# A change to a kernel

A Trainium2 kernel in raw Bass. Each change is traced through the code before it is run; then its result is given, and at the end why.

## The inputs

From the reference program:

~~~python
D_MODEL = 1024
BATCH = 1
SEQ = 256
DEPTH = 2
CHUNK = 64
D_PLE = 256
N_EVEN = (DEPTH + 1) // 2
N_ODD = DEPTH // 2
D_FF = 2816
A_HEADS = 8
A_KV_HEADS = 2
A_GROUP = A_HEADS // A_KV_HEADS
A_HEAD_DIM = 64
A_WIDTH = A_HEADS * A_HEAD_DIM
A_KV_WIDTH = A_KV_HEADS * A_HEAD_DIM
A_WINDOW = 128
A_PREV_CHUNKS = A_WINDOW // CHUNK
B_WIDTH = 512
B_BLOCKS = 8
B_BLOCK = B_WIDTH // B_BLOCKS
B_CONV = 4
RG_C = 8.0
AB_PROJ = A_WIDTH + 2 * A_KV_WIDTH + 2 * B_WIDTH
C_HEADS = 8
C_HEAD_DIM = 128
C_WIDTH = C_HEADS * C_HEAD_DIM
C_CONV = 4
C_PROJ = 4 * C_WIDTH + 2 * C_HEADS
DN_ALPHA = (2.0 * DEPTH) ** 0.25
DN_BETA = (8.0 * DEPTH) ** -0.25
LN_EPS = 1e-5
NORM_EPS = 1e-6
NEG = -1e30
GRID_W = 64
CTX_LEN = 256
HEAD_DIM = 64
A_GROUP_2 = A_HEADS // A_KV_HEADS
B_HEADS = 8
NA_ROWS = 8
NA_COLS = 16
Q_BLOCK = 128
ROPE_THETA = 10000.0
MLA_HEADS = 16
MLA_Q_LORA = 768
MLA_KV_LORA = 256
MLA_NOPE_DIM = 64
MLA_ROPE_DIM = 32
MLA_V_DIM = 64
CONV_WIDTH = 3
N_MOD = 6
EPS = 1e-6
def setup_inputs(seed=0):
    out = dict(first_inputs(seed))
    for name, value in second_inputs(seed + 1).items():
        if name != "x":
            out[name + "_2"] = value
    return out
def setup_inputs(seed=0):
    import zlib
    import numpy as np
    out = dict(_drawn_inputs(seed))
    spreads = {}
    factors = {'ple_bg': 8.0,
     'a_sinks': 8.0,
     'b_conv_b': 5.25,
     'b_ba': 8.0,
     'b_bx': 8.0,
     'c_norm_g': 8.0,
     'ctx_2': 5.83,
     'l0_q_gain_2': 8.0,
     'l0_k_gain_2': 8.0,
     'l0_rpb_2': 27.446,
     'l0_ln1_b_2': 2.795,
     'l0_conv_b_2': 8.0,
     'l0_ln2_b_2': 2.795,
     'l1_cq_gain_2': 8.0,
     'l1_ckv_gain_2': 8.0,
     'l1_w_uq_2': 5.629,
     'l1_ln1_b_2': 2.929,
     'l1_conv_b_2': 36.611,
     'l1_ln2_b_2': 2.867}
    for name, (base, spread) in spreads.items():
        noise = np.random.default_rng([zlib.crc32(name.encode()), seed]).standard_normal(out[name].shape)
        drawn = base * np.exp(spread * noise) if base else spread * noise
        out[name] = jnp.asarray(drawn.astype(out[name].dtype))
    for name, factor in factors.items():
        out[name] = (out[name] * factor).astype(out[name].dtype)
    return out
~~~

## The kernel

This version passes the check below. Parts that the changes do not touch are left out, as marked.

~~~python
from contextlib import ExitStack
import numpy as np
import concourse.bass as bass
from concourse import mybir
F32 = mybir.dt.float32
F32R = mybir.dt.float32r
ACT = mybir.ActivationFunctionType
ALU = mybir.AluOpType
AX = mybir.AxisListType
P = 128
D = 1024
KC = D // P
T = 256
# ... lines 14 to 82 left out
TILE0 = {}
# ... lines 84 to 86 left out
def _plan():
    raw = ffn = proj = 0
    for name, count in SECTIONS:
        n0 = len(LOADS)
        if name == "l0_ffn":
            FIRST["l0"], TILE0["l0"] = n0, len(TILES)
            t0, load = len(TILES), n0
            for k in range(NPAIR):
                slots, down = [load, load + 1], load + 2
                LOADS.extend(ROW[name] + r for r in (2 * k, 2 * k + 1, 2 * NPAIR + k, 3 * NPAIR + k))
                FREED.extend(("wl", t0 + 5 * k + 3 + j) for j in range(2))
# ... lines 98 to 107 left out
            for j in range(2):
                for k in range(NPAIR):
                    if k % 2 == 0:
                        LOADS.append(ROW[name] + 4 * NPAIR + k // 2)
                        FREED.append(("wl", t0 + (5 + j) * NPAIR + min(k + 1, NPAIR - 1) + 1))
# ... lines 113 to 120 left out
        if count == 3 * NPAIR:
            key, at = FFNS[ffn], []
            FIRST[key], TILE0[key] = n0, len(TILES)
            for j in range(count):
                at.append(len(LOADS))
                LOADS.append(ROW[name] + j)
                FREED.append(("wl", TILE0[key] + 6 * (j // 3) + (2, 5, 6)[j % 3]))
# ... lines 128 to 138 left out
        if j0 == 0:
            FIRST[name] = n0
            TILE0[name], RAW0[name] = len(TILES), raw
        for j in range(j0, j0 + count):
            AT[name, j] = n0 + j - j0
            LOADS.append(ROW[name] + j)
            if j in SPLIT.get(name, ()):
# ... lines 146 to 149 left out
                FREED.append(("wl", len(TILES)))
            elif name in ("alibi", "rpb"):
# ... lines 152 to 155 left out
    first, last, both = TILE0["c_k"], TILE0["c_out"] + 8, TILE0["l0"]
    turn = {"ffn1_1": 0, "ffn2_1": 4, "l1": 0}
    gate = TILE0["ple_g_1"]
    for i in range(len(TILES)):
        name = max((k for k in reversed(TILE0) if TILE0[k] <= i), key=TILE0.get)
        if name == "ple_g_1":
            BUF.append((4, 5, 2, 3, 4, 5, 0, 1)[i - gate])
        elif first <= i < last:
            BUF.append((i - first) % 4)
        elif both <= i < both + 7 * NPAIR:
            BUF.append((i - both) % 4)
        else:
            BUF.append((i - TILE0[name] + turn[name]) % NB if name in turn else i % NB)
        PREV.append(max((j for j in range(i) if BUF[j] == BUF[i]), default=None))
NB = 6
_plan()
LNS = ["ffn1_0", "ab", "ffn2_0", "ffn1_1", "c", "ffn2_1", "l0_1x", "l0_1c", "l0_2x", "l0_2c", "l1_1", "l1_2"]
Z0 = {"ffn1_0": 0, "ab": 8, "ffn2_0": 16, "ffn1_1": 24, "c": 32, "ffn2_1": 40, "l0_1x": 48, "l0_1c": 56, "l0_2": 64,
      "l1_1": 80, "l1_2": 88}
# ... lines 175 to 180 stand in the diff
CENTRED = LNS[6:10]
LN_GB = {name: (f"ln_g{k // 3}{k % 3}", f"ln_b{k // 3}{k % 3}") for k, name in enumerate(LNS[0:6])}
LN_COLS = ["l0_1", "l0_2", "l1_1"]
X_MADE = ["ffn1_0", "ffn1_1"]
# ... lines 185 to 190 left out
XSPLITS = ["ffn1_0", "ab", "ab2", "ffn2_0", "ple0", "ffn1_1", "c", "c2", "ffn2_1", "ple1", "l0_x", "l0_c", "l1"]
# ... lines 192 to 200 left out
    def at(self, name):
        return self.sem, self.names.index(name) + 1
    def end(self):
        return self.sem, len(self.names)
def build_program(nc, wstream, params, consts, xin, cin, pin, wab, crow, out):
    with ExitStack() as top:
# ... lines 207 to 209 left out
        def put(name, shape, dtype=F32, over=None):
            size = 4 * int(np.prod(shape))
            if over is None:
                at = place[0]
                place[0] += -(-size // 32) * 32
                assert place[0] <= nc.sbuf_usable_end, (name, place[0], nc.sbuf_usable_end)
            else:
                base, off = over
                at, room = spots[base]
                assert off + size <= room, (name, off, size, room)
                at += off
            spots[name] = (at, size)
            return nc.alloc_sbuf_tensor_at(name, [P] + list(shape), dtype, offset=at)
        spots = {}
        ring = put("ring", [RING, SLOT])
        XH = put("XH", [8192])
        X, H = put("X", [2, KC, T], over=("XH", 0)), put("H", [2, KC, T], over=("XH", 16384))
        xc = put("xc", [2, KC, 2, T], F32R, ("XH", 0))
        xc_whole = put("xc_whole", [2, KC, 2, T], over=("XH", 0))
        Z = put("Z", [2, KC, T])
        big = put("big", [17408])
        wh = put("wh", [NB, KC, P], F32R, ("big", 0))
        wl = put("wl", [NB, KC, P], F32R, ("big", 24576))
        xs = put("xs", [KC, 2, T], F32R, ("big", 49152))
# ... lines 234 to 253 left out
        ada_out = put("ada_out", [D], over=("free", 0))
        ps = top.enter_context(nc.psum_tensor("ps", [P, 8, 512], F32))
        def const(name):
            return CN[:, CCOL[name]:CCOL[name] + dict(CONSTS)[name]]
        def pcol(name, i=0, n=1):
            return PV[:, PCOL[name] + i:PCOL[name] + i + n]
        ident, mean, ones = const("ident"), const("mean"), const("ones")
        xs2 = put("xs2", [KC, 2, T], F32R, ("XH", 16384))
        flat = lambda buf, k: buf[:, 2 * k:2 * k + 2, :].rearrange("p a n -> p (a n)")
        row = lambda b: ps[:, b, 0:T]
        four = lambda b: ps[:, b, :].rearrange("p (u n) -> p u n", u=4)
        in_params, in_x0, in_consts, in_p, in_ctx, in_wab, out_done = (
            sem(n) for n in ("in_params", "in_x_first", "in_consts", "in_p", "in_ctx", "in_wab", "out_done"))
        in_x = [in_x0] + [sem(f"in_x_pair{q}") for q in (1, 2, 3)]
        slot_loaded = [sem(f"slot_loaded{i}") for i in range(RING)]
# ... lines 269 to 272 left out
        x_high, x_low = sem("x_high_done"), sem("x_low_done")
# ... lines 274 to 295 left out
        signal = {"wl": low_part, "pj": proj_done, "gu": gate_up_done, "dn": down_done, "ada": ada_done,
# ... lines 297 to 314 left out
        def parts_of(i):
            hi, lo = (fwh, fwl) if TILE0["l0"] <= i < TILE0["l1"] else (wh, wl)
            return hi[:, BUF[i], :, :], lo[:, BUF[i], :, :]
        def act_high(i):
            act.wait_ge(*loaded(TILES[i][0]))
            if PREV[i] is not None:
                name, value = TAKEN[PREV[i]]
                act.wait_ge(signal[name], value)
            act.activation(parts_of(i)[0], tile_of(i), ACT.Copy).then_inc(high_part, 1)
        def dve_low(i):
            hi, lo = parts_of(i)
            dve.wait_ge(high_part, i + 1)
            dve.tensor_tensor(lo, tile_of(i), hi.bitcast(F32), ALU.subtract).then_inc(low_part, 1)
        def act_high_half(i, h):
# ... lines 329 to 333 left out
            act.activation(parts_of(i)[0][:, c, :], tile_of(i)[:, c, :], ACT.Copy).then_inc(high_part if h else first_high, 1)
        def dve_low_half(i, h):
# ... lines 336 to 338 left out
            dve.tensor_tensor(lo[:, c, :], tile_of(i)[:, c, :], hi[:, c, :].bitcast(F32),
                              ALU.subtract).then_inc(low_part if h else first_low, 1)
        def act_xhigh(src):
            for c in range(0, KC, 2):
                act.activation(xs[:, c:c + 2, 0, :], src[:, c:c + 2, :], ACT.Copy).then_inc(x_high, 1)
        def dve_xlow(name, src):
            k = 4 * XSPLITS.index(name)
            for q in range(4):
                c = slice(2 * q, 2 * q + 2)
                dve.wait_ge(x_high, k + q + 1)
                dve.tensor_tensor(xs[:, c, 1, :], src[:, c, :], xs[:, c, 0, :].bitcast(F32),
                                  ALU.subtract).then_inc(x_low, 1)
        def x_split(name):
            return x_low, 4 * (XSPLITS.index(name) + 1)
        def pe_tile(i, b, parts=None):
            w = BUF[i]
            pe.wait_ge(low_part, i + 1)
            for c in range(KC):
                if parts is not None and c % 2 == 0:
                    pe.wait_ge(x_low, parts + c // 2 + 1)
                pe.matmul(row(b), wh[:, w, c, :], xs[:, c, 0, :], start=(c == 0), stop=False)
                pe.matmul(row(b), wl[:, w, c, :], xs[:, c, 0, :], start=False, stop=False)
                mm = pe.matmul(row(b), wh[:, w, c, :], xs[:, c, 1, :], start=False, stop=(c == KC - 1))
            mm.then_inc(proj_done, 1)
        def pe_two_tiles(i, b, b2, parts):
            pe.wait_ge(low_part, i + 2)
            for c in range(KC):
                if c % 2 == 0:
                    pe.wait_ge(x_low, parts + c // 2 + 1)
                for k, bank in enumerate((b, b2)):
                    w = BUF[i + k]
                    pe.matmul(row(bank), wh[:, w, c, :], xs[:, c, 0, :], start=(c == 0), stop=False)
                    pe.matmul(row(bank), wl[:, w, c, :], xs[:, c, 0, :], start=False, stop=False)
                    mm = pe.matmul(row(bank), wh[:, w, c, :], xs[:, c, 1, :], start=False, stop=(c == KC - 1))
                    if c == KC - 1:
                        mm.then_inc(proj_done, 1)
        def x_parts(name):
            return 4 * XSPLITS.index(name)
        def tile_done(i):
            name, value = TAKEN[i]
# ... lines 379 to 381 left out
        def act_cond_silu(j, load):
            act.wait_ge(in_cond[j], 16 * load)
            act.activation(cond[j][:, :], cond[j][:, :], ACT.Silu).then_inc(cond_ready[j], 1)
# ... lines 385 to 422 left out
        def ln_half(name):
            return LN_HALF.get(name, 0)
        def ln_banks(name):
            return LN_BANKS.get(name, (4, 5))
# ... lines 427 to 433 left out
        def x_target(name, part, c):
            if name in ("l0_1x", "l0_1c"):
                return xc[:, ln_half(name), c, part, :]
            return xs[:, c, part, :]
# ... lines 438 to 445 left out
        def pe_mean(name):
            for q in range(4):
                pe.wait_ge(*paired(name, q))
                mm = pe.matmul(row(ln_banks(name)[0]), mean, ln_scratch(name)[0][:, q, :], start=(q == 0), stop=(q == 3))
            mm.then_inc(mean_done, 1)
        def pe_variance(name):
            for q in range(4):
                pe.wait_ge(squares_paired, 4 * CENTRED.index(name) + q + 1)
                mm = pe.matmul(row(ln_banks(name)[1]), mean, ln_scratch(name)[1][:, 2 * q, :], start=(q == 0),
                               stop=(q == 3))
            mm.then_inc(var_done, 1)
        def pe_moments(name):
            i, (sums, sq) = LNS.index(name), ln_scratch(name)
            for q in range(4):
                pe.wait_ge(*paired(name, q))
                mm = pe.matmul(row(4), mean, sums[:, q, :], start=(q == 0), stop=(q == 3))
# ... lines 462 to 494 left out
        def dve_centre(name, q):
# ... lines 496 to 498 left out
            dve.tensor_tensor(z, z, spread(row(ln_banks(name)[0])), ALU.subtract).then_inc(centred, 1)
# ... lines 500 to 511 left out
        def dve_less_mean(name, q):
            dve.wait_ge(squared, 4 * LNS.index(name) + q + 1)
            z = z_pair(name, q)
            dve.tensor_tensor(z, z, spread(row(4)), ALU.subtract).then_inc(less_mean, 1)
# ... lines 516 to 523 left out
        def dve_low_of_gained(name, q):
            dve.wait_ge(x_high, x_parts(X_AFTER[name]) + q + 1)
# ... lines 526 to 529 left out
            low.then_inc(x_low, 1)
# ... lines 531 to 534 left out
        def dve_modulated_low(name, q):
# ... lines 536 to 541 left out
            dve.wait_ge(x_high, x_parts(X_AFTER[name]) + q + 1)
            dve.wait_ge(low_whole, 8 * k + 2 * q + 2)
            c = slice(2 * q, 2 * q + 2)
            dve.tensor_tensor(x_target(name, 1, c), x_whole(name, c), x_target(name, 0, c).bitcast(F32),
                              ALU.subtract).then_inc(x_low, 1)
# ... lines 547 to 566 left out
        def dve_moments(name):
# ... lines 568 to 573 left out
            dve.tensor_tensor(lnv[:, 0:T], row(5), rstd[:, 0:T], ALU.subtract).then_inc(var_ready, 1)
# ... lines 575 to 604 left out
        def act_factor(name):
            i, eps = LNS.index(name), int(LNS.index(name) >= 6)
            if name in CENTRED:
                act.wait_ge(var_done, i + 1)
                act.activation(lnv[:, 0:T], row(ln_banks(name)[1]), ACT.Ln, bias=ln_eps[:, eps:eps + 1]).then_inc(ln_done, 1)
# ... lines 610 to 614 left out
        def act_x_high(name, c):
# ... lines 616 to 622 left out
            if c % 2:
                h.then_inc(x_high, 1)
        def act_layer_norm(name):
            act.preload_act_table_set("natural_log_exp_and_others")
            act_moments(name)
            act_factor(name)
            for c in range(KC):
                act_x_high(name, c)
        def act_moments(name):
# ... lines 632 to 634 left out
            act.activation(rstd[:, 0:T], row(4), ACT.Square).then_inc(square_of_mean, 1)
        def x_normed(name):
            return x_done, 8 * (X_MADE.index(name) + 1)
        def act_scale(name, halves=slice(0, 1)):
            if name in X_AFTER.values():
                act.wait_ge(x_high, x_parts(name) + 4)
            act.activation(Z[:, halves, :, :], X[:, halves, :, :], ACT.Copy, scale=ALPHA).then_inc(z_scaled, 1)
        def act_residual_of_gained(name, c0, c1):
            act.wait_ge(*x_split(name))
            act.wait_ge(x_high, x_parts(name) + 4)
# ... lines 645 to 649 left out
        def act_residual(name, c0=0, c1=KC):
            n, j = LN_COLS.index(name[0:4]), ln_half(name)
            if name in X_AFTER:
                act.wait_ge(*x_split(X_AFTER[name]))
                act.wait_ge(x_high, x_parts(X_AFTER[name]) + 4)
# ... lines 655 to 672 left out
        def pe_ffn(f, name):
# ... lines 674 to 686 left out
            def gate_up_first():
# ... lines 688 to 691 left out
                for c in range(KC):
                    if f == 0 and c == 4:
                        pe.wait_ge(low_part, 2)
                    if c % 2 == 0:
                        pe.wait_ge(x_low, x_parts(name) + c // 2 + 1)
# ... lines 697 to 716 left out
        def act_ffn(f, name, src, conv=None, ahead=0, after=()):
# ... lines 718 to 720 left out
            else:
                for q in range(4):
                    c = slice(2 * q, 2 * q + 2)
                    act.wait_ge(in_x[q], 16)
                    act.activation(xs[:, c, 0, :], src[:, c, :], ACT.Copy).then_inc(x_high, 1)
# ... lines 726 to 732 left out
            def hidden(t):
                n, k, gate = NT * f + t, t % 4, ps[:, 4 + t % 4, 0:T]
                act.wait_ge(gate_up_done, n + 1)
                if conv is None:
                    act.activation(sg[:, k, :], gate, ACT.Silu).then_inc(silu_done, 1)
                else:
# ... lines 739 to 742 left out
                    act.activation(sg[:, k, :], cg[:, k, :], ACT.Silu).then_inc(silu_done, 1)
                act.wait_ge(hidden_done, n + 1)
                act.activation(hh[:, t % 2, :], hT[:, k, :], ACT.Copy).then_inc(hidden_high, 1)
# ... lines 746 to 775 left out
        def dve_ffn(f, name, src, coef, conv=None, ahead=0, after=(), beside=None):
            i0 = TILE0[name]
            if f == 0:
                for q in range(4):
                    c = slice(2 * q, 2 * q + 2)
                    dve.wait_ge(x_high, q + 1)
                    dve.tensor_tensor(xs[:, c, 1, :], src[:, c, :], xs[:, c, 0, :].bitcast(F32), ALU.subtract).then_inc(x_low, 1)
# ... lines 783 to 785 left out
            def hidden(t):
# ... lines 787 to 799 left out
                dve.tensor_tensor(hl[:, t % 2, :], hT[:, k, :], hh[:, t % 2, :].bitcast(F32),
                                  ALU.subtract).then_inc(hidden_low, 1)
# ... lines 802 to 828 left out
        def pe_raw_tiles(section, first, n_tiles, kc, rhs, N, bank, per_slot=2, M=P):
# ... lines 830 to 938 left out
        def act_attention(*parts, beside=()):
            steps, base = att_steps(parts)
            n = len(steps)
            for i in range(n + 3):
                j = i - 2
                if 0 <= j < n:
                    if j >= 2:
                        act.wait_ge(valued, base + j - 1)
                    for h in range(2):
                        act.wait_ge(transposed, 2 * (base + j) + h + 1)
                        act.activation(steps[j][0]["pt"][j % 2][:, 512 * h:512 * h + 512], ps[:, 4 + h, :],
                                       ACT.Copy).then_inc(p_copied, 1)
# ... lines 951 to 1007 left out
        def pe_mixer_ab():
            t0 = TILE0["ab_in"]
            def bank(u):
# ... lines 1011 to 1033 left out
            for n in range(KC):
                i, c = TILE0["ab_out"] + n, (n + 4) % KC
                pe.wait_ge(x_low, 4 * XSPLITS.index("ab2") + n // 2 + 1)
# ... lines 1037 to 1047 left out
        def act_mixer_ab():
# ... lines 1049 to 1053 left out
            for t in range(12):
# ... lines 1055 to 1061 left out
                if t >= 8:
                    act.wait_ge(*tile_done(t0 + t))
                    act.activation(ab_q[:, t - 8, :], row(t % 4), ACT.Copy, scale=0.125).then_inc(ab_out_a, 1)
# ... lines 1065 to 1079 left out
            act.activation(ab_k[:, :], row(0), ACT.Copy).then_inc(ab_out_a, 1)
# ... lines 1081 to 1083 left out
            for tt in range(2):
                act.wait_ge(*raw_tile("ab_in", 1 + tt))
                act.activation(ab_v[:, tt, :], ps[:, 1 + tt, 0:P], ACT.Copy).then_inc(ab_out_a, 1)
            def y_high(q):
                c = slice(2 * q, 2 * q + 2)
                act.activation(xs[:, c, 0, :], ab_y[:, c, :], ACT.Copy).then_inc(x_high, 1)
# ... lines 1090 to 1105 left out
        def dve_mixer_ab():
# ... lines 1107 to 1127 left out
            for t in range(12):
# ... lines 1129 to 1134 left out
                if t < 8:
                    dve.wait_ge(*tile_done(t0 + t))
                    dst = ab_bx[:, t, 3:T + 3] if t < 4 else ab_bg[:, t - 4, :]
                    dve.tensor_copy(dst, row(t % 4)).then_inc(ab_out_v, 1)
# ... lines 1139 to 1170 left out
            def y_low(n, q):
                c = slice(2 * q, 2 * q + 2)
                dve.wait_ge(x_high, k + n + 1)
                dve.tensor_tensor(xs[:, c, 1, :], ab_y[:, c, :], xs[:, c, 0, :].bitcast(F32),
                                  ALU.subtract).then_inc(x_low, 1)
# ... lines 1176 to 1195 left out
        def dve_add_branch(section, name, t, coef, half=0):
            if t == 0:
                dve.wait_ge(z_scaled, ZIN[{"l0_1x": "even", "l0_1c": "even", "l1_1": "odd"}.get(name, name)])
            if section in SPLIT:
                dve.wait_ge(*tile_done(TILE0[section] + t))
# ... lines 1201 to 1203 left out
            dve.scalar_tensor_tensor(z, row(t % 4), coef, z, ALU.mult, ALU.add).then_inc(z_done, 1)
# ... lines 1205 to 1219 left out
        def act_ple_proj(i, part):
            for k in (2 * part, 2 * part + 1):
                act.wait_ge(*raw_tile(f"ple_p_{i}", 2 * k + 1))
                act.activation(flat(ple_pp, k), ps[:, (6, 7, 0, 1)[k], :], ACT.Copy, scale=0.5).then_inc(ple_proj, 1)
# ... lines 1224 to 1230 left out
        def act_ple(i):
            t0 = TILE0[f"ple_g_{i}"]
            def x_high_of_pair(q):
                c = slice(2 * q, 2 * q + 2)
                act.wait_ge(x_ple, 2 * q + 2)
                act.activation(xs2[:, c, 0, :], X[:, 0, c, :], ACT.Copy).then_inc(x_high, 1)
# ... lines 1237 to 1261 left out
        def dve_ple(i):
            t0 = TILE0[f"ple_g_{i}"]
            def x_low_of_pair(q):
                c = slice(2 * q, 2 * q + 2)
                dve.wait_ge(x_high, x_parts("ffn1_1") + q + 1)
                dve.tensor_tensor(xs2[:, c, 1, :], X[:, 0, c, :], xs2[:, c, 0, :].bitcast(F32),
                                  ALU.subtract).then_inc(x_low, 1)
# ... lines 1269 to 1310 left out
        def act_even_high(q):
# ... lines 1312 to 1314 left out
            act.activation(e_xh[:, :, c, :], H[:, :, c, :], ACT.Copy).then_inc(e_x_high, 1)
        def dve_even_low(q):
            c = slice(2 * q, 2 * q + 2)
            dve.wait_ge(e_x_high, q + 1)
            dve.tensor_tensor(e_xl[:, :, c, :], H[:, :, c, :], e_xh[:, :, c, :].bitcast(F32),
                              ALU.subtract).then_inc(e_x_low, 1)
# ... lines 1321 to 1324 left out
        P0, PT0, c_z = (put(n, s, over=("big", o)) for n, s, o in
                        (("c_P0", [2, 8, CH], 16384), ("c_PT0", [2, 8, CH], 20480), ("c_z", [8, T], 16384)))
# ... lines 1327 to 1329 left out
        S = [None, put("c_S1", [8, P], over=("big", 40960)), put("c_S2", [8, P], over=("big", 45056)),
             put("c_S3", [8, P], over=("hsc", 0))]
        o_sq = put("c_osq", [4, 8, CH], over=("hsc", 4096))
        V, nWT, c_ksq, c_o = put("c_V", [8, 2, P], over=("H", 8192)), KB, H[:, 0], c_k
# ... lines 1334 to 1350 left out
        c_gate_v = Steps(sem("c_gate_vector"), ["eps", "b", "a", "neg", "sp", "g", "E", "eDm0", "eDm1", "gl", "b2", "left",
                                                "eD0", "eD1"])
        c_gate_a = Steps(sem("c_gate_scalar"), ["alog", "exp", "ln", "beta", "cols", "eD0", "eD1"]
                         + [f"eg{n}" for n in range(4)] + ["log", "b2", "inv"])
        c_tap, c_conv, c_silu, c_squared = (sem("c_" + n) for n in ("tap_done", "conv_done", "silu_done", "k_squared"))
        c_z_a = sem("c_z_done")
# ... lines 1357 to 1373 left out
        c_o_p = Steps(sem("c_out_tensor"), [f"o{c}" for c in range(4)] + [f"var{c}" for c in range(4)])
        c_o_a = Steps(sem("c_out_scalar"), [f"sq{c}" for c in range(4)] + [x for c in range(4) for x in (f"ln{c}", f"rn{c}")])
        c_o_v = Steps(sem("c_out_vector"), [f"r{c}" for c in range(4)] + [f"z{n}" for n in range(4)])
# ... lines 1377 to 1387 stand in the diff
                        mm = pe.matmul(ps[r, b, h * CH:h * CH + n], lhs(h, r), rhs(h, r), start=True, stop=True,
                                       skip_group_check=True)
                return mm
            def product(b, g, lhs, rhs):
                return blocks(b, lambda h, r: lhs[r, g, h, :], lambda h, r: rhs[r, g, h, :])
            def inverse(name, lhs, rhs, waits=(), bank=0):
                for g in G2:
                    for steps, step in waits:
                        pe.wait_ge(*steps.at((step, g)))
                    product(4 + 2 * g + bank, g, lhs, rhs).then_inc(*c_inv_p((name, g)))
            def flipped(name, src, waits, bank):
                for g in G2:
                    for steps, step in waits:
                        pe.wait_ge(*steps.at((step, g)))
                    blocks(4 + 2 * g + bank, lambda h, r: src[r, g, h, :],
# ... lines 1403 to 1461 left out
            def mean_of_squares(c, b):
                pe.wait_ge(c_qsq, 4)
                pe.wait_ge(*c_o_a.at(f"sq{c}"))
                pe.matmul(ps[:, b, :], ones, c_q[:, :, cs(c)], start=True, stop=False)
                pe.matmul(ps[:, b, :], ones, o_sq[:, c, :, :], start=False, stop=True).then_inc(*c_o_p(f"var{c}"))
            pe_two_tiles(t0, 0, 1, x_parts("c"))
# ... lines 1468 to 1512 left out
            inverse("PT1", P0, PT0, bank=1)
# ... lines 1514 to 1568 left out
            state_product(2)
            pe.wait_ge(c_att_v, 1)
            chunk_products(2, 1, c_q).then_inc(c_att_p, 1)
            outputs(0, 4)
# ... lines 1573 to 1595 stand in the diff
                act.wait_ge(*tile_done(t0 + t))
                act.activation(c_tile(t), row(t % 2), ACT.Copy, scale=pcol("c_cw", 72 + c_channel(t))).then_inc(c_tap, 1)
            def silu(t):
                act.wait_ge(c_conv, t + 1)
                act.activation(c_tile(t), c_tile(t), ACT.Silu).then_inc(c_silu, 1)
# ... lines 1601 to 1603 left out
            def copied(name, dst, bank):
                for g in G2:
                    act.wait_ge(*c_inv_p.at((name, g)))
                    act.activation(dst[:, g, :, :], heads_of(4 + 2 * g + bank), ACT.Copy).then_inc(*c_inv_a((name, g)))
            def square_o(c, b):
                act.wait_ge(*c_o_p.at(f"o{c}"))
                act.activation(o_sq[:, c, :, :], heads_of(b), ACT.Square, scale=P ** -0.5).then_inc(*c_o_a(f"sq{c}"))
            def norm_o(c, b):
                act.wait_ge(*c_o_p.at(f"var{c}"))
                rn = o_sq[:, c, :, :]
                act.activation(rn, heads_of(b), ACT.Ln, bias=c_eps[:, 1:2]).then_inc(*c_o_a(f"ln{c}"))
                act.wait_ge(*c_o_a.at(f"ln{c}"))
                act.activation(rn, rn, ACT.Exp, scale=-0.5).then_inc(*c_o_a(f"rn{c}"))
# ... lines 1617 to 1624 left out
            act.activation(g_e, g_e, ACT.Ln, bias=ones[:, 0:1]).then_inc(*c_gate_a("ln"))
# ... lines 1626 to 1669 left out
            act.preload_act_table_set("natural_log_exp_and_others")
# ... lines 1671 to 1673 left out
            act.activation(k_inv, k_log, ACT.Exp, scale=-1.0).then_inc(*c_gate_a("b2"))
            act.wait_ge(*c_gate_v.at("b2"))
# ... lines 1676 to 1730 left out
            for k, r in enumerate(RS):
                w = act.activation(nWT[:, :, 0, r], heads_of(4 + 2 * k), ACT.Copy)
            w.then_inc(*c_uw_a(("W", 0)))
            act_high(t0 + 27)
# ... lines 1735 to 1741 stand in the diff
                act.activation(S[1][:, QS[q], :], quad_of(5 + 2 * q), ACT.Copy).then_inc(c_s1, 1)
            act_high(t0 + 28)
            z_tile(1)
            act.wait_ge(*c_uw_p.at(("U", 1)))
            for q in G2:
                u = act.activation(V[:, QS[q], 1, :], quad_of(4 + 2 * q), ACT.Copy)
            u.then_inc(*c_uw_a(("U", 1)))
            act_high(t0 + 29)
            z_tile(2)
            act_high(t0 + 30)
            z_tile(3)
            act_high(t0 + 31)
            z_tile(4)
            act.wait_ge(c_att_p, 2)
            act.wait_ge(c_qg, 4)
            for k in range(4):
                act.activation(flat(c_q, k), flat(c_q, k), ACT.Square, scale=(P * 1e-6) ** 0.5).then_inc(c_qsq, 1)
            square_o(0, 4)
            act_high(t0 + 32)
# ... lines 1761 to 1780 stand in the diff
                act_high(i)
        def dve_mixer_c():
            t0 = TILE0["c_k"]
            def convolve(t):
                x, y = row(t % 2), c_tile(t)
# ... lines 1786 to 1793 left out
            def added(name, bank, alu=ALU.add, step=None):
                for g in G2:
                    dve.wait_ge(*c_inv_p.at((name, g)))
                    dve.tensor_tensor(Y[:, g, :, :], Y[:, g, :, :], heads_of(4 + 2 * g + bank),
# ... lines 1798 to 1811 left out
            def new_values(c):
                r, g = RS[c % 2], c // 2
                for q in G2:
                    dve.wait_ge(*c_scan_p.at(("WS", c, q)))
                    if c == 2:
                        dve.wait_ge(*c_uw_a.at(("U", 1)))
                    dve.tensor_tensor(V[r, QS[q], g, :], V[r, QS[q], g, :],
                                      ps[r, 5 + 2 * q, :].rearrange("p (h n) -> p h n", n=P),
                                      ALU.subtract).then_inc(*c_scan_v(("v", c, q)))
# ... lines 1821 to 1841 left out
            def scaled_o(c, b):
                dve.wait_ge(*c_o_a.at(f"rn{c}"))
                dve.tensor_tensor(c_o[:, :, cs(c)], heads_of(b), o_sq[:, c, :, :], ALU.mult).then_inc(*c_o_v(f"r{c}"))
            def gated_o(k):
                pair = flat(c_o, k)
                dve.scalar_tensor_tensor(pair, pair, pcol("c_ng"), flat(c_z, k), ALU.mult,
                                         ALU.mult).then_inc(*c_o_v(f"z{k}"))
            def o_low(k):
                dve.wait_ge(x_high, 4 * XSPLITS.index("c2") + k + 1)
                c = slice(2 * k, 2 * k + 2)
                dve.tensor_tensor(xs[:, c, 1, :], c_o[:, c, :], xs[:, c, 0, :].bitcast(F32), ALU.subtract).then_inc(x_low, 1)
            dve.memset(c_eps[:, 0:1], 1e-6)
            dve.memset(c_eps[:, 1:2], P * 1e-12).then_inc(*c_gate_v("eps"))
            dve_x("ffn1_1")
            dve_low(t0 + 2)
            convolve(0)
            dve_low(t0 + 3)
# ... lines 1859 to 1866 left out
            dve.wait_ge(*c_gate_a.at("ln"))
# ... lines 1868 to 1898 left out
            dve.wait_ge(*c_gate_a.at("b2"))
            dve.tensor_tensor(k_b2, g_beta, k_inv, ALU.mult).then_inc(*c_gate_v("b2"))
            dve.wait_ge(*c_gate_v.at("b2"))
# ... lines 1902 to 1953 left out
            added("X1", 0, ALU.subtract, "Ya")
# ... lines 1955 to 1963 left out
            added("X2", 1, ALU.subtract, "Yb")
# ... lines 1965 to 1978 left out
            new_values(1)
# ... lines 1980 to 1986 left out
            decayed_q(3)
            new_values(2)
            decayed_state(3)
# ... lines 1990 to 2014 stand in the diff
                    dve_pair("c", t // 2)
                if t + 4 < 8:
                    dve_low(TILE0["c_out"] + t + 4)
                elif t + 2 < 8:
# ... lines 2019 to 2045 left out
        def act_slot_high(s):
# ... lines 2047 to 2051 left out
            elif s >= 2 and s != 6:
                before, k = E_SLOTS[4 if s == 8 else s - 2]
                act.wait_ge(raw_done, FREED[FIRST[before] + k][1])
            act.activation(slot_high(s), slot(n), ACT.Copy).then_inc(e_high, 1)
        def dve_slot_low(s):
            n = FIRST[E_SLOTS[s][0]] + E_SLOTS[s][1]
            dve.wait_ge(e_high, s + 1)
            dve.tensor_tensor(ring_low[:, n % RING, :], slot(n), slot_high(s).bitcast(F32),
                              ALU.subtract).then_inc(e_low, 1)
# ... lines 2061 to 2189 left out
        def act_even_mixer():
# ... lines 2191 to 2208 left out
            act.activation(e_vt[:, :], ps[:, 7, :], ACT.Copy).then_inc(*e_out("vt"))
# ... lines 2210 to 2212 left out
            for t in range(4):
                act.wait_ge(raw_done, R_IN + 7 + t)
                act.activation(e_qB[:, t, :], ps[:, t, :], ACT.Copy, scale=0.125).then_inc(*e_out(f"qB{t}"))
# ... lines 2216 to 2218 left out
            act.activation(e_vA[:, :, :], four(6), ACT.Copy).then_inc(*e_out("vA"))
            for t in range(4):
                act.wait_ge(raw_done, R_IN + 11 + t)
                act.activation(e_kB[:, t, :], ps[:, t, :], ACT.Copy).then_inc(*e_out(f"kB{t}"))
# ... lines 2223 to 2225 left out
            for tt in range(4):
                act.wait_ge(raw_done, R_IN + 15 + tt)
                act.activation(e_vB[:, tt, :], ps[:, tt, :], ACT.Copy).then_inc(*e_out(f"vB{tt}"))
            def y_high(j, q):
# ... lines 2230 to 2235 left out
                act.activation(e_yh[:, j, c, :], e_y[:, j, c, :], ACT.Copy).then_inc(e_y_high, 1)
# ... lines 2237 to 2243 left out
        def dve_even_mixer():
# ... lines 2245 to 2274 left out
            def y_low(j, q):
                c = slice(2 * q, 2 * q + 2)
                dve.wait_ge(e_y_high, 4 * j + q + 1)
                dve.tensor_tensor(e_yl[:, j, c, :], e_y[:, j, c, :], e_yh[:, j, c, :].bitcast(F32),
                                  ALU.subtract).then_inc(e_y_low, 1)
# ... lines 2280 to 2296 left out
        def pe_both_ffn():
# ... lines 2298 to 2341 left out
            for c in range(KC):
                if c % 2 == 0:
                    pe.wait_ge(x_low, x_parts("l0_c") + c // 2 + 1)
# ... lines 2345 to 2364 left out
        def act_both_ffn():
# ... lines 2366 to 2384 left out
            def hidden(t, ahead=()):
# ... lines 2386 to 2392 left out
                act.activation(fsg[:, k, :, :], fcg[:, k, :, :], ACT.Silu).then_inc(silu_done, 1)
                buf, at = hidden_of(t)
                act.wait_ge(hidden_done, n + 1)
                act.activation(fh[:, k, :, :], buf[:, at, :, :], ACT.Copy).then_inc(hidden_high, 1)
            def last_high(m):
# ... lines 2398 to 2404 left out
                act.activation(next(last_parts(m)), buf[:, at:at + 2, j, :], ACT.Copy).then_inc(f_high, 1)
# ... lines 2406 to 2451 left out
        def dve_both_ffn():
# ... lines 2453 to 2483 left out
            def hidden(t, ahead=()):
# ... lines 2485 to 2498 left out
                dve.tensor_tensor(fl[:, k, :, :], buf[:, at, :, :], fh[:, k, :, :].bitcast(F32),
                                  ALU.subtract).then_inc(hidden_low, 1)
            def last_low(m):
# ... lines 2502 to 2505 left out
                dve.tensor_tensor(lo, buf[:, at:at + 2, j, :], hi.bitcast(F32), ALU.subtract).then_inc(f_low, 1)
# ... lines 2507 to 2617 left out
        def act_m_high(s):
# ... lines 2619 to 2630 left out
            act.activation(m_wh[M_PLACE[s]][:, 0:n], slot(m_load(s))[:, 0:n], ACT.Copy).then_inc(m_w_high, 1)
# ... lines 2632 to 2639 left out
        def act_y_high(q):
# ... lines 2641 to 2643 left out
            act.activation(m_yh[:, c, :], m_y[:, c, :], ACT.Copy).then_inc(m_y_high, 1)
        def dve_y_low(q):
            dve.wait_ge(m_y_high, q + 1)
            c = slice(2 * q, 2 * q + 2)
            dve.tensor_tensor(m_yl[:, c, :], m_y[:, c, :], m_yh[:, c, :].bitcast(F32), ALU.subtract).then_inc(m_y_low, 1)
# ... lines 2649 to 2655 left out
            def tile(s, at, b, kc, hi, lo, N, width, ready=None):
                w_hi, w_lo = m_parts(s, kc, width)
                pe.wait_ge(m_w_low, s + 1)
                for c in range(kc):
                    if ready is not None and c % 2 == 0:
                        pe.wait_ge(ready, c // 2 + 1)
                    pe.matmul(ps[:, b, 0:N], w_hi[:, c, at:at + P], hi[:, c, :], start=(c == 0), stop=False)
                    pe.matmul(ps[:, b, 0:N], w_lo[:, c, at:at + P], hi[:, c, :], start=False, stop=False)
                    mm = pe.matmul(ps[:, b, 0:N], w_hi[:, c, at:at + P], lo[:, c, :], start=False, stop=(c == kc - 1))
                mm.then_inc(raw_done, 1)
# ... lines 2666 to 2732 left out
        def act_odd_mixer():
            R_IN = RAW0["l1_in"]
            def rsqrt(i, N):
                act.wait_ge(*m_v_.at(f"eps{i}"))
                act.activation(m_rq[:, i, 0:N], m_rq[:, i, 0:N], ACT.Ln).then_inc(*m_a(f"ln{i}"))
                act.wait_ge(*m_a.at(f"ln{i}"))
                act.activation(m_rq[:, i, 0:N], m_rq[:, i, 0:N], ACT.Exp, scale=-0.5).then_inc(*m_a(f"rs{i}"))
            for t in range(6):
                act.wait_ge(raw_done, R_IN + t + 1)
                act.activation(m_cq_sq[:, t, :], row(t % 4), ACT.Square)
                act.activation(m_cq[:, t, :], row(t % 4), ACT.Copy).then_inc(*m_a(f"cq{t}"))
# ... lines 2744 to 2752 left out
            for q in range(3):
                act.activation(m_cqh[:, 2 * q:2 * q + 2, :], m_cq[:, 2 * q:2 * q + 2, :], ACT.Copy).then_inc(*m_a(f"cqh{q}"))
            for t in range(2):
                act.wait_ge(raw_done, R_IN + 7 + t)
                act.activation(m_ckv_sq[:, t, :], ps[:, 2 + t, :], ACT.Square)
                act.activation(m_ckv[:, t, :], ps[:, 2 + t, :], ACT.Copy).then_inc(*m_a(f"ckv{t}"))
            act.wait_ge(raw_done, R_IN + 9)
            act.activation(m_kr[0:ROPE, :], ps[0:ROPE, 0, :], ACT.Copy).then_inc(*m_a("kr"))
# ... lines 2761 to 2763 left out
            for c in range(2):
                act.activation(m_ckvh[:, c, :], m_ckv[:, c, :], ACT.Copy).then_inc(*m_a(f"ckvh{c}"))
# ... lines 2766 to 2772 left out
            for t in range(4):
                act.wait_ge(*raw_tile("l1_uq", 8 + t))
                act.activation(m_qr[:, t, :], row(t % 4), ACT.Copy, scale=m_scale).then_inc(*m_a(f"qr{t}"))
            for t in range(8):
                act.wait_ge(*raw_tile("l1_ukv", t))
                act.activation(m_k[0:NOPE, 2 * t, :], ps[0:64, t % 4, :], ACT.Copy).then_inc(*m_a(f"kn{t}"))
            for s_ in range(2):
                for tt in range(4):
                    act.wait_ge(*raw_tile("l1_ukv", 8 + 4 * s_ + tt))
                    act.activation(m_v[:, tt, s_ * 512:(s_ + 1) * 512], ps[:, tt, :],
                                   ACT.Copy).then_inc(*m_a(f"v{s_}{tt}"))
# ... lines 2784 to 2789 left out
        def dve_odd_mixer():
# ... lines 2791 to 2795 left out
            for i, (name, dst, N, n, gain) in enumerate((("cq", m_cq, T, 6, "cq_gain"),
# ... lines 2797 to 2813 left out
                else:
                    dve_m_low(2)
                    for c in range(2):
                        dve.wait_ge(*m_a.at(f"ckvh{c}"))
                        low = dve.tensor_tensor(m_ckvl[:, c, :], m_ckv[:, c, :], m_ckvh[:, c, :].bitcast(F32), ALU.subtract)
# ... lines 2819 to 2866 left out
        def tiles(section):
            return TILE0[section], TILE0[section] + 1
# ... lines 2869 to 2887 left out
        def act_program():
            act_ffn(0, "ffn1_0", X[:, 0], after=tiles("ab_in"))
            act.wait_ge(eps_set, 3)
            act_layer_norm("ffn1_0")
            act_mixer_ab()
            act_layer_norm("ab")
            act_ffn(1, "ffn2_0", None, ahead=2, after=tiles("ple_g_0"))
            act_layer_norm("ffn2_0")
            act_ple(0)
            act_ffn(2, "ffn1_1", X[:, 0], ahead=4, after=tiles("c_k"))
            act_layer_norm("ffn1_1")
            act_mixer_c()
            act.dma_start(X[:, 1, :, :], cin).then_inc(in_ctx, 16)
            act_layer_norm("c")
            act_ffn(3, "ffn2_1", None, ahead=2, after=tiles("ple_g_1"))
            act_layer_norm("ffn2_1")
            act_ple(1)
            act_even_mixer()
            act_both_ffn()
            act_odd_mixer()
# ... lines 2908 to 2910 left out
            act_layer_norm("l1_1")
            act_ffn(5, "l1", None, conv=1, ahead=2)
            act.preload_act_table_set("natural_log_exp_and_others")
# ... lines 2914 to 3031 left out
    def put(name, a):
        n = dict(CONSTS)[name]
        c[:, CCOL[name]:CCOL[name] + n] = a[:, 0:n]
# ... lines 3035 to 3072 left out
        at = (1, 0, 1)[u]
# ... lines 3074 to 3081 left out
    for name, at in (("c_q", 0), ("c_k", D), ("c_v", 2 * D), ("c_z", 3 * D)):
# ... lines 3083 to 3097 left out
    def put(name, a):
        a = np.asarray(a).reshape(-1, P).T
        pv[:, PCOL[name]:PCOL[name] + a.shape[1]] = a
# ... lines 3101 to 3127 left out
    for which, name in enumerate(("b_wa", "b_wx")):
# ... lines 3129 to 3145 left out
~~~

## The check

Each version is built for the chip and then run in the instruction-level simulator with its race detector on. The run must end, and the outputs must be finite and agree with the reference within bounds. A version can fail by a data race, a semaphore race, a deadlock, NaN or inf, wrong values, a read of memory that it has not written, or a refusal by the build. The simulator fills memory that was never written with NaN and refuses most reads of bytes that still belong to an earlier tile.

## Change 1, to the kernel above

~~~diff
--- before.py
+++ after.py
@@ -175,6 +175,7 @@
 LN_HALF = {"l0_1c": 1, "l0_2c": 1}
 LN_BANKS = {"l0_1c": (0, 1), "l0_2x": (0, 1)}
 LN_LATE = LNS[6:]
+C_LATE = {30: 5, 31: 3}
 POOLED = ["ffn1_0", "ab", "ffn2_0", "ffn1_1", "ffn2_1", "l1_2"]
 PAIR0 = {name: sum(1 if k in POOLED else 4 for k in LNS[0:i]) for i, name in enumerate(LNS)}
 MOMENTS = LNS[0:6] + LNS[10:12]
@@ -1377,11 +1378,13 @@
         def pe_mixer_c():
             t0 = TILE0["c_k"]
             def tile(t):
-                if t >= 26:
+                if t >= 30:
+                    pe.wait_ge(*c_o_a.at(f"ln{t - 30}"))
+                elif t >= 26:
                     pe.wait_ge(c_z_a, t - 25)
                 elif t >= 2:
                     pe.wait_ge(c_conv, t - 1)
-                pe_tile(t0 + t, t % 2)
+                pe_tile(t0 + t, C_LATE.get(t, t % 2))
             def blocks(b, lhs, rhs, n=CH):
                 for h in range(8):
                     for r in RS:
@@ -1573,23 +1576,24 @@
             tile(29)
             from_state(3)
             outputs(1, 6)
-            tile(30)
             pe.wait_ge(c_att_v, 2)
             outputs(2, 2)
-            tile(31)
             outputs(3, 7)
             mean_of_squares(0, 5)
             mean_of_squares(1, 3)
-            pe.wait_ge(c_z_a, 7)
+            pe.wait_ge(c_z_a, 5)
             mean_of_squares(2, 0)
+            pe.wait_ge(c_z_a, 6)
+            mean_of_squares(3, 1)
+            tile(30)
+            tile(31)
+            pe.wait_ge(*c_o_a.at("ln3"))
+            pe_two_tiles(TILE0["c_out"], 0, 1, x_parts("c2"))
             pe.wait_ge(c_z_a, 8)
-            mean_of_squares(3, 1)
-            pe.wait_ge(*c_o_a.at("ln1"))
-            k = 4 * XSPLITS.index("c2")
-            for t in range(8):
+            for t in range(2, 8):
                 if t >= 4:
                     pe.wait_ge(z_done, Z0["c"] + t - 3)
-                pe_tile(TILE0["c_out"] + t, t % 4, k if t == 0 else None)
+                pe_tile(TILE0["c_out"] + t, t % 4)
         def act_mixer_c():
             t0 = TILE0["c_k"]
             def tap(t):
@@ -1735,7 +1739,7 @@
             silu(23)
             def z_tile(t):
                 act.wait_ge(*tile_done(t0 + 24 + t))
-                act.activation(c_z[:, t, :], row(t % 2), ACT.Silu).then_inc(c_z_a, 1)
+                act.activation(c_z[:, t, :], row(C_LATE.get(24 + t, t % 2)), ACT.Silu).then_inc(c_z_a, 1)
             z_tile(0)
             for q in G2:
                 act.wait_ge(*c_scan_p.at(("Kv", 0, q)))
@@ -1761,20 +1765,24 @@
             z_tile(5)
             square_o(1, 6)
             act_high(t0 + 33)
-            z_tile(6)
-            act_high(t0 + 34)
+            act.preload_act_table_set("natural_log_exp_and_others")
             square_o(2, 2)
-            z_tile(7)
-            act.preload_act_table_set("natural_log_exp_and_others")
-            act_high(t0 + 35)
             square_o(3, 7)
             norm_o(0, 5)
             norm_o(1, 3)
             norm_o(2, 0)
             norm_o(3, 1)
-            for k in range(4):
+            def o_high(k):
                 act.wait_ge(*c_o_v.at(f"z{k}"))
                 act.activation(xs[:, 2 * k:2 * k + 2, 0, :], c_o[:, 2 * k:2 * k + 2, :], ACT.Copy).then_inc(x_high, 1)
+            z_tile(6)
+            o_high(0)
+            o_high(1)
+            z_tile(7)
+            o_high(2)
+            o_high(3)
+            act_high(t0 + 34)
+            act_high(t0 + 35)
             for t in range(4, 8):
                 act_high(TILE0["c_out"] + t)
             for i in tiles("ffn2_1"):
@@ -1990,25 +1998,26 @@
             dve_low(t0 + 31)
             state(3)
             attention(1)
+            new_values(3)
             dve_low(t0 + 32)
-            new_values(3)
             dve_low(t0 + 33)
-            dve_low(t0 + 34)
-            dve_low(t0 + 35)
             scaled_o(0, 4)
             scaled_o(1, 6)
             scaled_o(2, 2)
             scaled_o(3, 7)
             dve.wait_ge(*c_o_v.at("r3"))
-            dve.wait_ge(c_z_a, 8)
+            dve.wait_ge(c_z_a, 6)
             gated_o(0)
             gated_o(1)
             o_low(0)
             gated_o(2)
             o_low(1)
+            dve.wait_ge(c_z_a, 8)
             gated_o(3)
             o_low(2)
             o_low(3)
+            dve_low(t0 + 34)
+            dve_low(t0 + 35)
             for t in range(8):
                 dve_add_branch("c_out", "c", t, 1.0)
                 if t % 2:
~~~

### Trace

1. Hunks in order.
 - `C_LATE = {30: 5, 31: 3}` is a new bank map.
 - `tile(t)` in `pe_mixer_c`: t >= 30 waits `c_o_a` at ln0/ln1 and writes bank 5 or 3.
 - PE tail: tiles 30 and 31 move after the four `mean_of_squares`. Waits on `c_z_a` become 5 and 6, then 8 later. `c_out` tiles 0 and 1 go through `pe_two_tiles` into banks 0 and 1 after a wait on ln3.
 - `z_tile` reads the `C_LATE` bank.
 - ACT tail: the table preload moves up. z_tile(6) and z_tile(7) move after `norm_o`, interleaved with `o_high(k)`, which writes `xs`. act_high(t0+34) and act_high(t0+35) move to the end.
 - DVE tail: new_values(3) moves before dve_low(t0+32). dve_low(t0+34) and (t0+35) follow o_low(3). The `c_z_a` wait of 8 is split into 6 and 8.

2. Bank 5 for tile 30. Earlier user: `mean_of_squares(0, 5)`, read by `norm_o(0, 5)` through `act.activation(rn, heads_of(b), ACT.Ln...)`, which increments ln0. `pe.wait_ge(*c_o_a.at(f"ln{t - 30}"))` with t=30 waits for ln0. The Exp that follows works on `rn` in SBUF. Tile 31 in bank 3 waits for ln1, the reader of `mean_of_squares(1, 3)`. Both banks are free when overwritten.

3. Banks 0 and 1 for the variances. `mean_of_squares(2, 0)` now waits `c_z_a` 5. The last user of bank 0 is tile 28, read by z_tile(4), the fifth increment. Bank 1 holds tile 29, read by z_tile(5), the sixth, and the wait is 6. The old 7 and 8 were for tiles 30 and 31, which have left these banks. The lowered counts are right.

4. `c_out` banks. `pe_two_tiles(TILE0["c_out"], 0, 1, ...)` overwrites banks 0 and 1, last read by ln2 and ln3. ACT is a strict FIFO and the wait is for ln3, which needs var3, and ln2 is in front of it in the same counter. Tile 2 takes bank 2, read by `scaled_o(2, 2)`. Its increment r2 precedes r3, which DVE waits for before gated_o(0) and so before every `o_low`; PE has waited for those `x_low` values. Tile 3 takes bank 3, read by z_tile(7), covered by `pe.wait_ge(c_z_a, 8)`. For t >= 4 the `z_done` wait remains.

5. Does anything deadlock?
 - Of the `c_z_a` counts PE needs only 6 to reach var3. z_tile(5) stands before `square_o(1, 6)` on ACT and needs only tile 29.
 - ACT's norms need var0 to var3, issued before tile 30. Tile 30 needs ln0 and `low_part` for t0+30, printed before `state(3)` for t0+31 and thus earlier still.
 - ACT z_tile(6) needs tile 30. o_high(0) and o_high(1) need z0 and z1. DVE gives both after `c_z_a` 6 without needing z_tile(6).
 - o_low(1) needs the second `x_high` of c2, from o_high(1), ahead of z_tile(7).
 - z_tile(7) needs tile 31, which needs ln1. Then DVE passes `c_z_a` 8, gives z3, and o_high(3) proceeds.
 - `pe_two_tiles` waits `low_part` for tiles t0+32 and t0+33. dve_low(t0+32) and (t0+33) sit before `scaled_o`. Tile t0+34 needs dve_low(t0+34), after o_low(3), which needs act_high(t0+34), after o_high(3). That one waits for the previous user of its buffer, (34-4)=30, already done.
 No cycle appears.

6. Counters. `proj_done` order stays 30, 31, 32, 33: in `pe_two_tiles` the last chunk increments for k=0, then k=1. `high_part` and `low_part` still rise in tile order 32, 33, 34, 35. The Steps order of `c_o_a` (sq0..3, ln0, rn0, ...) is unchanged. `c_o_v` remains r0..r3, z0..z3.

7. Silu after the preload of `natural_log_exp_and_others`: the Trainium skill says a pass of the compiler back end puts a table load before each activation that needs one, so this costs time and not values. `c_z[:, 6]` and `c_z[:, 7]` are written before `gated_o(3)` reads them, by the wait on 8.

8. `xs`, the buffer both sides share. `pe_tile` reads `xs[:, c, 0, :]` and `xs[:, c, 1, :]` for c = 0..7, and tiles 30 and 31 therefore still need the split of section "c". The new `o_high(0)` writes `xs[:, 0:2, 0, :]`, and `o_low(0)` writes `xs[:, 0:2, 1, :]`. Is tile 31 finished by then?
 Before the change z_tile(7), with `act.wait_ge(*tile_done(t0 + 24 + t))` at t=7, preceded every write into `xs`; DVE's wait for `c_z_a` 8 before gated_o(0) gave the same.
 After the change ACT runs z_tile(6), which waits for tile 30 only, then o_high(0), o_high(1), and only then z_tile(7).

9. Could z0 or z1 carry the missing order? `act.wait_ge(*c_o_v.at("z0"))` depends on gated_o(0), which waits r3 and `c_z_a` 6. r3 depends on rn3, which depends on var3, issued on PE before tile 30. `c_z_a` 6 comes from z_tile(5), on tile 29. None depends on tile 31. In the other direction tile 31 waits for ln1 and `low_part`, nothing from o_high. Both orders are unconstrained.

10. Timing by hand: while PE runs tile 30, DVE can finish gated_o(0) and gated_o(1). When tile 30 completes, PE starts the 24 matmuls of tile 31 and ACT runs z_tile(6), one 256-column activation, then rewrites chunks 0 and 1 and afterwards 2 and 3 of `xs` high. PE is working through those chunks in the same window. DVE's o_low(0) and o_low(1) rewrite the low parts likewise. A late chunk read would also corrupt channel tile 7 of `c_z`, but the unordered access comes first.

11. `o_high(2)` and `o_high(3)` follow z_tile(7) and are safe. `pe_two_tiles` is ordered after all by `x_low`.

12. Weighing: banks, counts and progress hold up. The accesses of `xs` chunks 0 to 3 by ACT (and DVE) against tile 31's matmuls on PE have no ordering on any schedule. The forecast is that the race detector reports a data race on `xs`, ahead of any comparison of values.

Verdict before the run: it fails with a data race (chance of passing: 4 in 100).

### Result

The version failed with a data race.

~~~text
RaceCondition: Single-core race (core 0)
WRITE(xs_59) without proper synchronization with prior op READ(xs_59) which is PE instruction #7165, but this WRITE is only synchronized with PE instructions through #7163.
Prior Instruction I-7896 :  PE Matmult out=[dt.float32@ps_set+1536:[[4096, 128], [1, 256]]] in=[dt.float32r@xs_59_set:[[4096, 128], [1, 256]], dt.float32r@wl_58_set+3072:[[6144, 128], [1, 128]]] start_tensor_calc=False stop_tensor_calc=False tile_size=(128, 128) tile_position=(0, 0) 
Current Instruction I-18045 : ACT Activation wait:S[c_out_vector]>=5 out=[dt.float32r@xs_59_set:[[4096, 128], [512, 2], [1, 256]]] in=[dt.float32@c_k_110_set:[[2048, 128], [1, 512]], 0, 1, 0] func=ActivationFunctionType.Copy  update:S[x_high_done]++1
~~~

## Trying a fix

Steps 8 and 9 found this: I-18045, waiting `c_out_vector`>=5 (z0), is `o_high(0)`; I-7896, PE #7165, is tile 31's read of `xs`, in bank 3 (1536/512). Placing `z_tile(7)` before `o_high(0)` supplies the missing `tile_done` wait, also for `o_high(1)` and both `o_low` calls.

~~~diff
--- before.py
+++ after.py
@@ -1777,7 +1777,7 @@
                 act.activation(xs[:, 2 * k:2 * k + 2, 0, :], c_o[:, 2 * k:2 * k + 2, :], ACT.Copy).then_inc(x_high, 1)
             z_tile(6)
+            z_tile(7)
             o_high(0)
             o_high(1)
-            z_tile(7)
             o_high(2)
             o_high(3)
~~~

ACT passes the completion of tile 31 before any write into `xs`, and each `o_low` follows its `x_high`, so the low halves are ordered too. Tile 31 needs only ln1 and its weight parts, nothing from `o_high`, so no cycle arises, and the `c_z_a` and `x_high` counts keep their order. The remaining risk is a second fault in the moved lines or in a left-out one; a pass is likely. Chance of passing: 90 in 100.

The patched version passed the check.

The pass bears out the missing order between tile 31 and the writes into `xs`; the patched version was not run on a chip. That `tile_done` waits for the whole tile rests on left-out lines 379 to 381, which the pass supports. The patch cures the race. It gives up the overlap of `o_high(0)`, `o_high(1)` and the low parts behind them with tile 31, which in the change was the race itself. An `act.wait_ge(*tile_done(t0 + 31))` before `o_high(0)` would serve as well.

## Why change 1 failed

A buffer may be refilled only after its last reader has finished, and every write on another engine needs that order, through a wait on its own engine or a chain of waits. Before the change `z_tile(7)` stood ahead of every write of the `c2` split into `xs` on ACT, and the wait for `c_z_a` 8 did the same on DVE. The change lifted both: it put `z_tile(7)` behind `o_high(1)` and lowered DVE's wait before `gated_o(0)` to 6.

The race is a risk on a chip too: the Trainium skill's architecture page calls unsynchronised concurrent access to the same memory a real hazard.

The trace in hindsight. The forecast was right. Steps 8 and 9 decided it, and they hold. The message names `o_high(0)` alone; `o_high(1)`, `o_low(0)` and `o_low(1)`, which the trace also counted, were unordered by the same code. Step 5 rests partly on left-out lines: `dve_low(t0 + 30)` and the `TAKEN` entries behind buffer reuse are not printed. The patched version keeps the moved tiles, the banks and the counts and passes, which in the simulator supports steps 2 to 4 and 6, and step 5 but for the place of `z_tile(7)`, which the patch moved.

To carry over. When the readers of a buffer, or the waits for them, are moved against the writes that refill it, find the wait that ordered the last old read before the first new write, and check that every new write still comes after such a wait, on its own engine or through a chain of waits.
